# A change to a kernel

A Trainium2 kernel in Tile. Each change is traced through the code before it is run; then its result is given, and at the end why.

## The inputs

From the reference program:

~~~python
D_MODEL = 1024
BATCH = 1
SEQ = 256
DEPTH = 2
DEC_BATCH = 8
DEC_SEQ = 8
PAST_LEN = 2048
PAGE_SIZE = 128
GLA_HEADS = 4
GLA_DK = D_MODEL // 8
GLA_DV = D_MODEL // 4
GLA_GATE_RANK = 16
GLA_GATE_NORM = 16.0
GLA_CHUNK = 64
RWKV_HEAD = 64
RWKV_HEADS = D_MODEL // RWKV_HEAD
RWKV_WIDTH = RWKV_HEADS * RWKV_HEAD
RWKV_DECAY_LORA = 64
RWKV_A_LORA = 64
RWKV_G_LORA = 128
RWKV_GN_EPS = 64e-5
LRU_WIDTH = D_MODEL
LRU_BLOCKS = 8
LRU_BLOCK = LRU_WIDTH // LRU_BLOCKS
LRU_C = 8.0
CONV_W = 4
SSD_INNER = D_MODEL
SSD_HEADDIM = 64
SSD_HEADS = SSD_INNER // SSD_HEADDIM
SSD_GROUPS = 2
SSD_STATE = 128
SSD_CHUNK = 64
SSD_CONV_CH = SSD_INNER + 2 * SSD_GROUPS * SSD_STATE
D_FF = -(-8 * D_MODEL // (3 * 256)) * 256
NORM_EPS = 1e-6
GLA_COLS = 2 * GLA_HEADS * GLA_DK + 2 * GLA_HEADS * GLA_DV + GLA_GATE_RANK
RWKV_COLS = 3 * RWKV_WIDTH + RWKV_DECAY_LORA + RWKV_A_LORA + RWKV_G_LORA
IN0 = GLA_COLS + RWKV_COLS
MIX0 = GLA_HEADS * GLA_DV + RWKV_WIDTH
~~~

The reference program's inputs, by name, type and shape:

~~~text
x_prompt: float32 [1, 256, 1024]
x_sample: float32 [8, 8, 1024]
state_gla: float32 [8, 4, 128, 256]
state_rwkv: float32 [8, 16, 64, 64]
state_rwkv_shift: float32 [8, 3328]
state_lru: float32 [8, 1024]
state_lru_conv: float32 [8, 3, 1024]
state_ssd: float32 [8, 16, 64, 128]
state_ssd_conv: float32 [8, 3, 1536]
w_in0: float32 [1024, 6416]
gla_w_a2: float32 [16, 512]
gla_b_a: float32 [512]
gla_g_norm: float32 [256]
rwkv_mu: float32 [3328]
rwkv_w0: float32 [1024]
rwkv_w2: float32 [64, 1024]
rwkv_a0: float32 [1024]
rwkv_a2: float32 [64, 1024]
rwkv_g2: float32 [128, 1024]
rwkv_k_k: float32 [1024]
rwkv_k_a: float32 [1024]
rwkv_r_k: float32 [16, 64]
rwkv_ln_w: float32 [1024]
rwkv_ln_b: float32 [1024]
w_out0: float32 [2048, 1024]
w_in1: float32 [1024, 4624]
lru_conv_w: float32 [4, 1024]
lru_conv_b: float32 [1024]
lru_w_r: float32 [8, 128, 128]
lru_b_r: float32 [8, 128]
lru_w_i: float32 [8, 128, 128]
lru_b_i: float32 [8, 128]
lru_lambda: float32 [1024]
ssd_conv_w: float32 [4, 1536]
ssd_conv_b: float32 [1536]
ssd_dt_bias: float32 [16]
ssd_a_log: float32 [16]
ssd_d: float32 [16]
ssd_norm_w: float32 [1024]
w_out1: float32 [2048, 1024]
g_mix: float32 [2, 1024]
g_ffn: float32 [2, 1024]
w_ffn_gate: float32 [2, 1024, 2816]
w_ffn_up: float32 [2, 1024, 2816]
w_ffn_down: float32 [2, 2816, 1024]
g_final: float32 [1024]
~~~

## The kernel

This version passes the check below. Parts that the changes do not touch are left out, as marked.

~~~python
import math
from contextlib import ExitStack
import concourse.bass as bass
import concourse.tile as tile
from concourse import mybir
from concourse._compat import with_exitstack
from concourse.masks import make_identity
F32 = mybir.dt.float32
F32R = mybir.dt.float32r
I32 = mybir.dt.int32
AF = mybir.ActivationFunctionType
OP = mybir.AluOpType
AX = mybir.AxisListType
PSUM = bass.MemoryType.PSUM
P = 128
D = 1024
KD = 8
NP_ = 256
NS = 64
NT = 320
NB = 8
DFF = 2816
KF = DFF // P
R0 = 3088
GAMMA = math.exp(-0.5)
LNEXP = "natural_log_exp_and_others"
class Net:
    def __init__(self, ctx, tc, A, O):
        self.ctx, self.tc, self.nc, self.A, self.O = ctx, tc, tc.nc, A, O
        self.n = 0
        self.cst = ctx.enter_context(tc.tile_pool(name="cst", bufs=1))
        self.wp = ctx.enter_context(tc.tile_pool(name="wp", bufs=1))
        self.xp = ctx.enter_context(tc.tile_pool(name="xp", bufs=1))
        self.sp = ctx.enter_context(tc.tile_pool(name="sp", bufs=1))
        self.ps = ctx.enter_context(tc.tile_pool(name="ps", bufs=1, space=PSUM))
        self.dr = ctx.enter_context(tc.tile_pool(name="dr", bufs=1, space=bass.MemoryType.DRAM))
        self.NSP = 8
        self.wide, self.turn, self.nlo = False, 0, 0
        self.dq = self.nc.sync
        self.NACC, self.NMX, self.NBX = self.PS
    def nm(self, s):
        self.n += 1
        return f"{s}_{self.n}"
    def t(self, pool, shape, tag, bufs=1, dt=F32):
        bufs = self.BUFS.get(tag, bufs)
        return pool.tile(list(shape), dt, name=self.nm(tag), tag=tag, bufs=bufs)
    def acc(self):
        self.turn += 1
        return self.bx() if self.wide and self.turn % 5 in (1, 3) else self.t(self.ps, [P, 512], "acc", self.NACC)
    def mx(self):
        return self.t(self.ps, [P, 512], "mx", self.NMX)
    def bx(self):
        return self.t(self.ps, [P, 512], "bx", self.NBX) if self.NBX else self.mx()
    def traced(self):
        return self.nc.cur_bb.bb.instructions
    def after(self, start, ins):
        for i in self.traced()[start:]:
            if i.engine is not None:
                self.tc.add_manual_dep(i, ins.name, mybir.DependencyInfo(
                    mybir.DependencyClass.NoSync, mybir.DependencyReason.DATA), reason="order of the stages")
    def tables(self, name):
        t = self.traced()
        ins = next(i for i in reversed(t) if i.engine == mybir.EngineType.Activation)
        start = len(t)
        self.nc.scalar.preload_act_table_set(name)
        self.after(start, ins)
    def act(self, out, in_, f, scale=1.0, bias=None):
        if bias is None:
            self.nc.scalar.activation(out, in_, f, scale=scale)
        else:
            self.nc.scalar.activation(out, in_, f, scale=scale, bias=bias)
    def tt(self, out, a, b, op, eng=None):
        (eng or self.nc.vector).tensor_tensor(out, a, b, op=op)
    def stt(self, out, a, s, b, op0, op1):
        self.nc.vector.scalar_tensor_tensor(out, a, s, b, op0=op0, op1=op1)
    def mm(self, out, l, r, start=True, stop=True):
        self.nc.tensor.matmul(out, l, r, start=start, stop=stop)
    def tr(self, out, in_):
        k = in_.shape[0]
        self.nc.tensor.transpose(out, in_, self.ident[:k, :k])
    def sel(self, ap, pattern, base, cm, fill=0.0, op=None):
        self.nc.gpsimd.affine_select(out=ap, in_=ap, pattern=pattern, compare_op=op or OP.is_ge,
                                     fill=fill, base=base, channel_multiplier=cm)
# ... lines 84 to 100 left out
    def rows_in(self, out, rows):
        ps = self.mx()
        n = rows.shape[0]
        for r0 in range(0, n, P):
            k = min(P, n - r0)
            s = self.t(self.cst, [P, P], "rows", 3)
            self.dq.dma_start(out=s[:k], in_=rows[r0:r0 + k])
            self.tr(ps[:, r0:r0 + k], s[:k])
        self.nc.vector.tensor_copy(out, ps[:, :n])
    def rows_out(self, cols, *dst):
        n = cols.shape[1]
        for r0 in range(0, n, P):
            k = min(P, n - r0)
            ps = self.mx()
            self.tr(ps[:k, :P], cols[:, r0:r0 + k])
            s = self.t(self.cst, [P, P], "rows", 3)
            self.nc.vector.tensor_copy(s[:k], ps[:k, :P])
            for c0, rows in dst:
                lo, hi = max(r0, c0), min(r0 + k, c0 + rows.shape[0])
                if lo < hi:
                    self.dq.dma_start(out=rows[lo - c0:hi - c0], in_=s[lo - r0:hi - r0])
    def params(self, pool, tag, specs, dq=None):
        nc = self.nc
        rows = sum(s[2] for s in specs)
        raw = self.t(self.cst, [P, P], "rows", 3)
        at, r = {}, 0
# ... lines 127 to 130 left out
        ps = self.mx()
# ... lines 132 to 135 left out
    def spread(self, dst, src):
        self.nc.gpsimd.tensor_copy(dst[:, :, 0:8], src.rearrange("p (b t) -> p b t", t=8))
    def split(self, src, pool=False):
        s = self.t(self.sp, [P, 2, NT], "sp", self.NSP, F32R)
        self.act(s[:, 0, :], src, AF.Copy)
        self.tt(s[:, 1, :], src, s[:, 0, :].bitcast(F32), OP.subtract, self.nc.gpsimd if pool else None)
        return s
    def wraw(self, w, r0, nk, c0, nc_):
        raw = self.t(self.wp, [P, 8, P], "wraw", 3)
        self.nc.sync.dma_start(out=raw[:, :nk, :nc_],
                               in_=w[r0:r0 + nk * P, c0:c0 + nc_].rearrange("(k p) c -> p k c", p=P))
        return raw
    def wload(self, w, r0, nk, c0, nc_):
        raw = self.early.pop(0) if self.early else self.wraw(w, r0, nk, c0, nc_)
        res = []
        for k0 in range(0, nk, 4):
            n = min(4, nk - k0)
            hi, lo = (self.t(self.wp, [P, 4, P], t, 5, F32R)[:, :n, :nc_] for t in ("whi", "wlo"))
            r = raw[:, k0:k0 + n, :nc_]
            self.act(hi, r, AF.Copy)
            self.nlo += 1
            self.tt(lo, r, hi.bitcast(F32), OP.subtract, self.nc.gpsimd if not self.wide and self.nlo % self.PLO == 0 else None)
            res += [(hi[:, k], lo[:, k]) for k in range(n)]
        return res
    def lin(self, acc, w, r0, xs, c0, nc_=P, start=True, stop=True):
        n = len(xs)
        for k0 in range(0, n, 8):
            nk = min(8, n - k0)
            for k, (hi, lo) in enumerate(self.wload(w, r0 + k0 * P, nk, c0, nc_)):
                x = xs[k0 + k]
                a = start and k0 + k == 0
                z = stop and k0 + k == n - 1
                o = acc[:nc_, :NT]
                self.mm(o, hi, x[:, 0, :], a, False)
                self.mm(o, hi, x[:, 1, :], False, False)
                self.mm(o, lo, x[:, 0, :], False, z)
    def rstd(self, sq, n, eps, out):
        ps = self.mx()
        for i, s in enumerate(sq):
            self.mm(ps[:, :NT], self.ones, s, i == 0, i == len(sq) - 1)
        self.act(out, ps[:, :NT], AF.Ln, 1.0 / n, self.eps[eps])
        self.act(out, out, AF.Exp, -0.5)
    def sumsq(self, x, c, tmp, eng=None, tables=LNEXP):
        if c == 0:
            self.sq = []
        self.sq.append(tmp())
        self.act(self.sq[-1], x[:, c, :], AF.Square)
        if 0 < c < KD - 1:
            q = self.sq.pop()
            self.tt(self.sq[0], self.sq[0], q, OP.add, eng or self.nc.gpsimd)
        if c == KD - 2 and tables:
            self.tables(tables)
    def norm_r(self, sq=None):
        r = self.t(self.cst, [P, NT], "nr")
        self.rstd(sq or self.sq, D, 1e-6, r)
        return r
    def norm(self, tmp, x, g, r, room, first, when):
# ... lines 193 to 207 left out
        return h
    def proj(self, h, w, c0, n=P):
        a = self.acc()
        if h.first == 0:
            self.lin(a, w, 0, h.x, c0, n)
            return a[:n, :NT]
        h.first -= 1
        h.calls += 1
        self.lin(a, w, 0, h.raw, c0, n)
        t = h.tmp()[:n]
        self.tt(t, a[:n, :NT], h.r[:n], OP.mult)
        if h.calls == h.when:
            h.x = []
            for c in range(KD):
                y = self.t(self.sp, [P, NT], "hy", 2)
                self.stt(y, h.src[:, c, :], h.g[:, c:c + 1], h.r, OP.mult, OP.mult)
                h.x.append(self.split(y, c % 3 == 2 and not self.wide))
        return t
    def new_x(self):
        return self.t(self.xp, [P, KD, NT], "x")
    def load_x(self, pool):
        nc, A = self.nc, self.A
# ... lines 230 to 232 left out
        for hf in range(2):
# ... lines 234 to 240 left out
    def turn_x(self, raws):
        for c in range(KD):
            ps = self.acc()
            for g in range(3):
                r, n = raws[c // 4 * 3 + g]
                self.tr(ps[:, g * P:g * P + n], r[:n, c % 4 * P:(c % 4 + 1) * P])
            self.nc.vector.tensor_copy(self.x[:, c, :], ps[:, :NT])
    def ffn(self, layer, g, r, last=None, aside=None):
        nc, A = self.nc, self.A
        wg, wu, wd = (A[n][layer] for n in ('w_ffn_gate', 'w_ffn_up', 'w_ffn_down'))
        with self.tc.tile_pool(name=f"ffn{layer}", bufs=1, reuse_waits="tile") as p:
# ... lines 252 to 280 left out
    def out_proj(self, w, chunks, tmp, xd=None):
        for i in range(0, len(chunks), 8):
            xs = []
            for _, c in chunks[i:i + 8]:
                if c.tensor.name.startswith("gd"):
                    t = self.t(self.m0, [P, NT], "go", self.NGO)
                    self.nc.sync.dma_start(out=t, in_=c)
                    c = t
                xs.append(self.split(c))
            if xd is not None:
                self.x = self.new_x()
                self.nc.sync.dma_start(out=self.x, in_=xd)
                xd = None
            for m in range(KD):
                a = self.acc()
                self.lin(a, w, chunks[i][0], xs, m * P)
                self.tt(self.x[:, m, :], self.x[:, m, :], a[:, :NT], OP.add)
                if i + 8 >= len(chunks):
                    self.sumsq(self.x, m, tmp)
        return self.norm_r()
    def final(self, p, g):
        nc, O = self.nc, self.O
# ... lines 303 to 306 left out
        def chunk(c):
            y = self.t(p, [P, NT], "fy", 2)
            self.act(y, self.x[:, c, :], AF.Copy, g[:, c:c + 1])
            z = f.z = self.mx()
            for i, (c0, _) in enumerate(cols):
                self.tr(z[:, i * P:(i + 1) * P], y[:, c0:c0 + P])
            if c < KD - 1:
                nc.vector.tensor_copy(o[:, :, c * P:(c + 1) * P], z[:, :384].rearrange("p (i v) -> p i v", i=3))
# ... lines 315 to 335 left out
    def masks0(self, pool):
# ... lines 337 to 377 left out
        nc.gpsimd.memset(self.rst[:, NP_::8], 0.0)
    def mix_shift(self, acc, ch, dst):
        nc = self.nc
        m = self.prev[ch % 2]
        self.act(dst, acc, AF.Copy, self.omu[:, ch:ch + 1])
        self.act(m[:, 1:NT], acc[:, 0:NT - 1], AF.Copy, self.p0['mu'][:, ch:ch + 1])
        nc.vector.tensor_copy(self.shg[:, :, ch], acc[:, 255:NT:8])
        nc.gpsimd.tensor_copy(m[:, NP_::8], self.shT[:, :, ch])
        self.tt(dst, dst, m, OP.add, nc.gpsimd)
    def layer0(self):
        nc, A, O, tc = self.nc, self.A, self.O, self.tc
        with ExitStack() as cx:
            self.l0 = p = cx.enter_context(tc.tile_pool(name="l0", bufs=1, reuse_waits="tile"))
            self.m0 = cx.enter_context(tc.tile_pool(name="m0", bufs=1, reuse_waits="tile"))
# ... lines 392 to 419 left out
            W = A['w_in0']
# ... lines 421 to 431 left out
            G = self.gla_front(h, W)
# ... lines 433 to 448 left out
    def shift_out(self):
        v = lambda o: o.rearrange("b (c p) -> (b c) p", p=P)
        self.rows_out(self.shg.rearrange("p j c -> p (j c)"), (0, v(self.O[4])), (26, v(self.O[11])))
    PS = 3, 3, 2
    NG0, NGO = 7, 4
    PLO = 99999
    BUFS = {'AR': 2, 'BV': 2, 'wc': 2}
    def f1(self, role, bufs=1):
        return self.t(self.m0, [P, NT], role, bufs)
    def vp(self):
        return self.t(self.m0, [P, 384], "vp", 2)
    def b2(self):
        return self.t(self.m0, [P, 512], "b2", 4)
# ... lines 462 to 491 left out
    def rwkv_back(self, q):
        self.rwkv_sample(q)
        self.rwkv_inverse(q)
        self.rwkv_prompt(q)
        return self.rwkv_norm(q)
    def rwkv_pair(self, q, m, i, h, W, kr, kn):
# ... lines 498 to 504 left out
        for dst, ch in ((r, m), (v, 16 + m)):
# ... lines 506 to 508 left out
        self.dq.dma_start(out=wa[0:64], in_=self.A['rwkv_w2'][:, cs])
        self.dq.dma_start(out=wa[64:128], in_=self.A['rwkv_a2'][:, cs])
# ... lines 511 to 530 left out
        BK = self.t(self.m0, [P, 640], "BK", 2).rearrange("p (c a t) -> p c a t", c=5, a=2)
# ... lines 532 to 576 left out
    def solve(self, U, X, tmp, n):
        nc = self.nc
        r = U.shape[0]
        nc.gpsimd.memset(X, 0.0)
        Xf = X.rearrange("p a b -> p (a b)")
        nc.gpsimd.memset(Xf[:, 0::n + 1], 1.0)
        for i in range(n - 2, -1, -1):
            k = n - 1 - i
            t3 = tmp[:, :k * k].rearrange("p (c j) -> p c j", j=k)
            self.tt(t3, X[:, i + 1:, i + 1:].rearrange("p j c -> p c j"),
                    U[:, i, i + 1:].unsqueeze(1).to_broadcast([r, k, k]), OP.mult)
            nc.vector.tensor_reduce(X[:, i, i + 1:], t3, axis=AX.X, op=OP.add, negate=True)
    def rwkv_inverse_s(self, q):
# ... lines 590 to 592 left out
        U, X, T = t[:32, 512:576], t[:32, 576:640], t[:32, 640:704]
# ... lines 594 to 614 left out
    def rwkv_inverse(self, q):
        nc = self.nc
        A = self.t(self.m0, [P, 512], "UA", 1)
        T = self.t(self.m0, [P, 512], "T", 1)
        U = self.t(self.m0, [P, 16, 16], "U", 1)
        X = self.t(self.m0, [P, 16, 8], "X", 1)
# ... lines 621 to 654 left out
        DT = T[0:64].rearrange("p (h g t) -> p h g t", h=2, g=8)
# ... lines 656 to 704 left out
    def rwkv_sa(self, q, c, R):
        pair = [self.bx(), self.bx()]
        for m in range(2):
            for hh in range(2):
                hs = slice(hh * 64, hh * 64 + 64)
                self.mm(pair[hh][0:64, m * 64:m * 64 + 64], (q.Tt[hs, m, c, :] if c < 4 else q.Ts[hs, m, :]),
                        R[hs, m, :])
        for hh in range(2):
            hs, z = slice(hh * 64, hh * 64 + 64), pair[hh]
            self.act(q.SV[0:64, :, c, hs], z[0:64, :128].rearrange("p (m k) -> p m k", m=2), AF.Copy, -1.0)
    def rwkv_y(self, q, c, S):
        z = self.bx()
        for m in range(2):
            for hh in range(2):
                hs = slice(hh * 64, hh * 64 + 64)
                if S is not None:
                    self.mm(z[hs, m * 64:m * 64 + 64], S[hs, m, :], q.AR[hs, m, c, 1, :], m == 0, False)
        for m in range(2):
            for hh in range(2):
                hs = slice(hh * 64, hh * 64 + 64)
                self.mm(z[hs, m * 64:m * 64 + 64], q.SV[:, m, c, hs], q.G[:, m, c, hh, :], S is None and m == 0, m == 1)
        return z[:, :128].rearrange("p (m t) -> p m t", m=2)
    def rwkv_prompt(self, q):
        nc = self.nc
        S = None
        for c in range(4):
            R = q.BV[:, :, c, :]
            if c:
# ... lines 733 to 737 left out
                R = self.t(self.m0, [P, 2, 64], "rw", 2)
# ... lines 739 to 756 left out
            S = Sn
# ... lines 758 to 762 left out
        self.dq.dma_start(out=self.O[3][0, q.n * 4:q.n * 4 + 4].rearrange("h v k -> v h k"),
                            in_=o.rearrange("v (h k) -> v h k", k=64))
    def rwkv_sample(self, q):
        nc, A, O = self.nc, self.A, self.O
# ... lines 767 to 788 left out
        zz = z[:, :256].rearrange("p (m b a t) -> p m b a t", m=2, b=NB, a=2)
        RT = self.t(self.m0, [P, 2, 64], "rw", 2)
# ... lines 791 to 799 left out
        R = self.t(self.m0, [P, 2, 64], "rw", 2)
# ... lines 801 to 829 left out
    def rwkv_norm(self, q):
        nc, p0 = self.nc, self.p0
        yc, sq = (self.t(self.m0, [P, 2, NT], "fn", 2) for _ in range(2))
        for i in range(2):
            Y = q.BV[:, i].rearrange("p c t -> p (c t)")
# ... lines 835 to 878 left out
    def stack(self, src, first):
        t = self.g1_(F32R)
        v = t[:, :256].rearrange("p (b a t) -> p b a t", b=NB, a=4)
        hi, lo = (v[:, :, 0::2], v[:, :, 1::2]) if first else (v[:, :, 0:2], v[:, :, 2:4])
        s = src[:, NP_:NT].rearrange("p (b t) -> p b t", t=8)
        for a in range(2):
            self.act(hi[:, :, a], s, AF.Copy)
        for a in range(2):
            self.tt(lo[:, :, a], s, hi[:, :, 0].bitcast(F32), OP.subtract)
        return t
    def g1_(self, dt=F32):
        return self.t(self.m0, [P, NT], "gg", self.NG0, dt)
    def gla_front(self, h, W):
        nc, A, O, p0 = self.nc, self.A, self.O, self.p0
# ... lines 893 to 896 left out
        self.dq.dma_start(out=a2, in_=A['gla_w_a2'])
        self.act(al, self.proj(h, W, 2048, 16), AF.Copy)
        b = self.t(self.m0, [P, 4, NT], "gb")
        M = [self.g1_() for _ in range(4)]
# ... lines 901 to 914 left out
    def gla_head(self, i, G, h, W):
        nc, A, O = self.nc, self.A, self.O
# ... lines 917 to 929 left out
        QZ = self.QZ[i % 2]
# ... lines 931 to 938 left out
        PT = self.PT[i % 2]
# ... lines 940 to 973 left out
        S = [None]
# ... lines 975 to 987 left out
        self.dq.dma_start(out=O[2][0, i], in_=S[4])
        o = [self.t(self.m0, [P, NT], "go", self.NGO) for _ in range(2)]
        Z = [self.mx(), self.mx()]
# ... lines 991 to 1064 left out
    def masks1(self, pool):
        nc = self.nc
        self.mk1p, self.mk1s = self.t(pool, [P, 64], "mk1p"), self.t(pool, [64, 64], "mk1s")
        nc.gpsimd.memset(self.mk1p, 1.0)
        nc.gpsimd.memset(self.mk1s, 1.0)
        for b in (0, 64):
            self.sel(self.mk1p[b:b + 64], [[1, 64]], 0, -1)
        self.sel(self.mk1s, [[1, 64]], 0, -1)
        self.sel(self.mk1s.rearrange("p (b t) -> p b t", t=8), [[-8, 8], [0, 8]], 0, 1)
        self.last = []
        for r in (63, 127):
            t = self.t(pool, [P, P], f"last{r}")
            nc.gpsimd.memset(t, 1.0)
            self.sel(t, [[0, P]], -r, 1)
            self.sel(t, [[0, P]], r, -1)
            self.last.append(t)
        m = self.t(pool, [P, 4], "mk32")
        nc.gpsimd.memset(m, 1.0)
# ... lines 1083 to 1088 left out
        nc.gpsimd.memset(self.rs16[:, NP_::8], 0.0)
        self.idr1 = self.t(pool, [P, P], "idr1", 1, F32R)
        nc.vector.tensor_copy(self.idr1, self.ident)
    def g1(self, dt=F32):
        return self.t(self.m1, [P, NT], "g1", self.NG1, dt)
    LS, LM, CP, LC = 0, 0, 0, 0
    TB = 'n'
    CE_, NXP = 0, 3
    XC0, XCF, XC1 = 1, 3, 3
    ORD = 's0A4B'
    NG1, NS4, L1F, FF = 10, 13, 4, 4
    def s4(self):
        return self.t(self.m1, [P, 1024], "s4", self.NS4)
    def conv(self, acc, ch, n, w, b, st, out):
        nc = self.nc
        E = self.CE_ and nc.gpsimd or nc.vector
        tap = lambda j: w[:, j * n + ch:j * n + ch + 1]
        v = lambda t, m: t.rearrange("p (b j c) -> p b j c", j=3, c=n)[:, :, :, ch]
        x, y = self.cx[ch % 3], self.t(self.m1, [P, 347], "cy", self.NXP)
        xs, ys = (t[:, 259:].rearrange("p (b t) -> p b t", t=11) for t in (x, y))
        E.tensor_copy(xs[:, :, 0:3], v(st[0], 8))
        self.act(x[:, 3:259], acc[:, 0:NP_], AF.Copy)
        self.act(xs[:, :, 3:], acc[:, NP_:NT].rearrange("p (b t) -> p b t", t=8), AF.Copy)
        after = v(st[1], 9)
        nc.gpsimd.tensor_copy(after[:, 0:8], xs[:, :, 8:])
        nc.gpsimd.tensor_copy(after[:, 8], x[:, 256:259])
        self.act(y[:, :344], x[:, :344], AF.Identity, tap(0), b[:, ch:ch + 1])
        for j in (1, 2):
            self.stt(y[:, :344], x[:, j:j + 344], tap(j), y[:, :344], OP.mult, OP.add)
        self.stt(out[:, :NP_], x[:, 3:259], tap(3), y[:, :NP_], OP.mult, OP.add)
        self.stt(out[:, NP_:].rearrange("p (b t) -> p b t", t=8), xs[:, :, 3:], tap(3), ys[:, :, 0:8], OP.mult, OP.add)
    def conv_states(self, state, n, tag):
        st = self.t(self.l1, [P, 24 * n], tag + "i")
        self.rows_in(st, state.rearrange("b j (c p) -> (b j c) p", p=P))
        return st, self.t(self.l1, [P, 27 * n], tag + "o")
    def conv_out(self, st, n, prompt, sample):
        r = lambda o: o.rearrange("b j (c p) -> (b j c) p", p=P)
        self.rows_out(st[1], (0, r(sample)), (24 * n, r(prompt)))
    def layer1_prep(self, _):
        nc, A, O, tc = self.nc, self.A, self.O, self.tc
        p = self.l1
        rows = lambda n: A[n].rearrange("(n p) -> n p", p=P)
        flat = lambda n: A[n].rearrange("a (n p) -> (a n) p", p=P)
        p1 = self.params(p, "p1", [('lw', flat('lru_conv_w'), 32), ('lb', rows('lru_conv_b'), 8),
                                   ('br', A['lru_b_r'], 8), ('bi', A['lru_b_i'], 8),
                                   ('lam', rows('lru_lambda'), 8)])
        p1.update(self.params(p, "p2", [('sw', flat('ssd_conv_w'), 48), ('sb', rows('ssd_conv_b'), 12),
                                        ('nw', rows('ssd_norm_w'), 8)]))
        self.p1 = p1
# ... lines 1138 to 1141 left out
        nl, pl = self.t(p, [P, 8], "nl"), self.t(p, [P, 8], "pl")
        with tc.tile_pool(name="spl", bufs=1, reuse_waits="tile") as q:
            nc.vector.tensor_scalar(nl, p1['lam'], -1.0, None, op0=OP.mult)
            self.softplus(lambda r, n: self.t(q, [r, n], 'spl', 3), pl, nl)
        nc.vector.tensor_scalar(nl, pl, -4.0, None, op0=OP.mult)
        nc.vector.tensor_scalar(pl, pl, 4.0, None, op0=OP.mult)
        self.nl, self.pl = nl, pl
        v16 = self.t(p, [16, 2], "v16")
        for i, n in enumerate(('ssd_dt_bias', 'ssd_a_log')):
            self.dq.dma_start(out=v16[:, i:i + 1], in_=A[n].rearrange("(h a) -> h a", a=1))
        self.act(v16[:, 1:2], v16[:, 1:2], AF.Exp)
        nc.vector.tensor_scalar(v16[:, 1:2], v16[:, 1:2], -1.0, None, op0=OP.mult)
        self.v16 = v16
        self.dcol = self.t(p, [P, 8], "dcol")
        for hh in range(2):
            self.dq.dma_start(out=self.dcol[hh * 64:hh * 64 + 64],
                                in_=A['ssd_d'].rearrange("(m a) -> a m", a=2)[hh].partition_broadcast(64))
        self.lpad = self.conv_states(A['state_lru_conv'], 8, "lst")
        self.spad = self.conv_states(A['state_ssd_conv'], 12, "sst")
        self.lsT, self.lsg = self.t(p, [P, 8, 8], "lsT"), self.t(p, [P, 9, 8], "lsg")
        self.rows_in(self.lsT.rearrange("p b n -> p (b n)"), A['state_lru'].rearrange("b (n p) -> (b n) p", p=P))
    def layer1(self, r):
        nc, A, O, tc = self.nc, self.A, self.O, self.tc
        with ExitStack() as cx:
            self.m1 = cx.enter_context(tc.tile_pool(name="m1", bufs=1, reuse_waits="tile"))
            room = []
            for _ in range(8):
                room.append(self.t(self.m1, [P, 1024], "s4", self.NS4, F32R)[:, :640].rearrange("p (a t) -> p a t", a=2))
            h = self.norm(self.g1, self.x, self.g['m1'], r, lambda: room.pop(0), self.L1F, self.XC1 + 1)
            self.cx = [self.t(self.m1, [P, 347], f"cx{i}") for i in range(3)]
            for x in self.cx:
                nc.gpsimd.memset(x[:, 0:3], 0.0)
            W = A['w_in1']
            ssd, lru = [], []
            s = self.ssd_dt(h, W)
            for k in self.ORD:
                if k in '04':
                    lru += self.lru_front(int(k), h, W)
                elif k == 's':
                    self.ssd_front(s, h, W)
                else:
                    ssd += self.ssd_back(s, h, W, ("AB".index(k),), lambda n: self.lru_gate(n, lru[n], h, W))
            return self.out_proj(A['w_out1'], [(0, c) for c in lru] + [(1024, c) for c in ssd], self.g1)
    def lru_front(self, n0, h, W):
        nc, A, p1 = self.nc, self.A, self.p1
        E = self.t(self.m1, [P, 4, NT], "lre", 1)
        ai = []
        for k in range(4):
            n = n0 + k
            col = lambda t: t[:, n:n + 1]
            a = self.proj(h, W, 1024 + n * P)
            xc = self.g1()
            self.conv(a, n, 8, p1['lw'], p1['lb'], self.lpad, xc)
            th = []
            for nm_, b in (('lru_w_r', self.hbr), ('lru_w_i', self.hbi)):
                w = self.t(self.m1, [P, P], "lrw", 2)
                self.dq.dma_start(out=w, in_=A[nm_][n])
                z = self.mx()
                self.mm(z[:, :NT], w, xc)
                t = self.g1()
                self.act(t, z[:, :NT], AF.Tanh, 0.5, col(b))
                th.append(t)
            r, i = th
            av, e = self.g1(), E[:, k, :]
            self.act(av, r, AF.Exp, col(self.nl), col(self.nl))
            self.act(r, r, AF.Tanh, col(self.pl), col(self.pl))
            self.act(e, av, AF.Square)
            self.stt(e, e, 1.0, r, OP.add, OP.mult)
            self.stt(i, i, 1.0, xc, OP.add, OP.mult)
            ai.append((av, i))
        self.act(E, E, AF.Sqrt, 0.25)
        res = []
        for k in range(4):
            n = n0 + k
            av, i = ai[k]
            self.tt(i, i, E[:, k, :], OP.mult, nc.gpsimd)
            t8 = self.t(self.m1, [P, 8], "t8", 2)
            self.tt(t8, av[:, NP_::8], self.lsT[:, :, n], OP.mult)
            self.tt(i[:, NP_::8], i[:, NP_::8], t8, OP.add)
            nc.vector.memset(av[:, NP_::8], 0.0)
            hs = self.t(self.l1, [P, NT], "mo", 8)
            nc.vector.tensor_tensor_scan(hs, av, i, 0.0, op0=OP.mult, op1=OP.add)
            nc.vector.tensor_copy(self.lsg[:, :, n], hs[:, 255:NT:8])
            res.append(hs)
        return res
    def lru_gate(self, n, hs, h, W):
        x, s = self.g1(), self.g1()
        self.act(x, self.proj(h, W, n * P), AF.Copy)
        self.act(s, x, AF.Square)
        self.stt(s, s, 1.0 / 0.044715, x, OP.add, OP.mult)
        self.act(s, s, AF.Tanh, 0.044715 * math.sqrt(2.0 / math.pi))
        self.stt(s, s, 1.0, x, OP.add, OP.mult)
        self.stt(hs, s, 0.5, hs, OP.mult, OP.mult)
    def layer1_states(self, _):
        O = self.O
        self.conv_out(self.lpad, 8, O[6], O[13])
        self.conv_out(self.spad, 12, O[8], O[15])
        v = lambda o: o.rearrange("b (n p) -> (b n) p", p=P)
        self.rows_out(self.lsg.rearrange("p j n -> p (j n)"), (0, v(O[5])), (8, v(O[12])))
    def ssd_dt(self, h, W):
        nc, A, O, p1 = self.nc, self.A, self.O, self.p1
        q = type("Ssd", (), {})()
        pl = self.m1
        R = self.t(pl, [96, NT], "R3")
# ... lines 1246 to 1249 left out
        ps = self.mx()
# ... lines 1251 to 1257 left out
        ps = self.mx()
# ... lines 1259 to 1276 left out
        csd, ecd, dwd = (self.t(self.dr, s, n) for s, n in (([5, 16, 64], "csd"), ([16, NT], "ecd"), ([16, NS], "dwd")))
        self.dq.dma_start(out=csd.rearrange("c h t -> h c t"), in_=cs.rearrange("h (c t) -> h c t", t=64))
        self.dq.dma_start(out=ecd, in_=ec)
        self.dq.dma_start(out=dwd, in_=dw)
        q.L = [self.s4().rearrange("p (h t) -> p h t", t=64) for _ in range(2)]
        q.Ls = self.s4()[:64].rearrange("p (h t) -> p h t", t=64)
        for c2 in range(2):
            for g in range(2):
                self.dq.dma_start(out=q.L[g][c2 * 64:c2 * 64 + 64].rearrange("p h t -> p (h t)"),
                                    in_=csd[2 * g + c2].rearrange("h t -> (h t)").partition_broadcast(64))
        self.dq.dma_start(out=q.Ls.rearrange("p h t -> p (h t)"),
                            in_=csd[4].rearrange("h t -> (h t)").partition_broadcast(64))
        q.CE, q.DW = self.t(pl, [P, 8, NT], "CE"), self.t(pl, [P, 8, NS], "DW")
        for m in range(8):
            for hh in range(2):
                r = slice(hh * 64, hh * 64 + 64)
                self.dq.dma_start(out=q.CE[r, m, :], in_=ecd[2 * m + hh].partition_broadcast(64))
                self.dq.dma_start(out=q.DW[r, m, :], in_=dwd[2 * m + hh].partition_broadcast(64))
        ps = self.mx()
        for g, n in ((0, P), (1, P), (2, 64)):
            self.tr(ps[:n, g * 96:g * 96 + 96], R[:, g * P:g * P + n])
        TK = self.t(pl, [P, 3, 96], "TK")
        nc.vector.tensor_copy(TK[:, 0:2], ps[:, :192].rearrange("p (g c) -> p g c", g=2))
        nc.vector.tensor_copy(TK[:64, 2], ps[:64, 192:288])
        ps = self.mx()
        for c in range(4):
            self.mm(ps[:, c * 16:c * 16 + 16], self.last[c % 2], TK[:, c // 2, 32:48])
        dec = self.t(pl, [P, 4, 16], "dec")
        self.act(dec, ps[:, :64].rearrange("p (c h) -> p c h", c=4), AF.Exp)
        for x, tk, r in ((q.L[0], TK[:, 0, 32:48], P), (q.L[1], TK[:, 1, 32:48], P), (q.Ls, TK[:64, 2, 32:48], 64)):
            self.tt(x, x, tk.unsqueeze(2).to_broadcast([r, 16, 64]), OP.subtract, self.LS and nc.gpsimd)
            (nc.gpsimd if self.LM else nc.vector).tensor_scalar(x, x, 0.0, None, op0=OP.min)
            self.act(x, x, AF.Exp)
        q.TK, q.dec = TK, dec
        return q
    def ssd_front(self, q, h, W):
        nc, A, O, p1 = self.nc, self.A, self.O, self.p1
        pl, TK, dec = self.m1, q.TK, q.dec
        def silu(ch, pool, tag, bufs):
            a = self.proj(h, W, 3072 + ch * P)
            y = self.g1()
            self.conv(a, ch, 12, p1['sw'], p1['sb'], self.spad, y)
            o = self.t(pool, [P, NT], tag, bufs)
            self.act(o, y, AF.Silu)
            return o
        B, q.C = [], []
        for gr in range(2):
            B.append(silu(8 + gr, pl, "bc", 4))
            q.C.append(silu(10 + gr, pl, "bc", 4))
        for gr in range(2):
            z = self.mx()
            for c in range(4):
                o = slice((c % 2) * 64, (c % 2) * 64 + 64)
                t = slice(c * 64, c * 64 + 64)
                self.mm(z[o, (c // 2) * 64:(c // 2) * 64 + 64], B[gr][:, t], q.C[gr][:, t])
            self.mm(z[0:64, 128:192], B[gr][:, NP_:], q.C[gr][:, NP_:])
            cb = self.g1()
            hs = slice(gr * 8, gr * 8 + 8)
            for g in range(2):
                self.tt(cb[:, g * 64:g * 64 + 64], z[:, g * 64:g * 64 + 64], self.mk1p, OP.mult)
                self.tt(q.L[g][:, hs], q.L[g][:, hs], cb[:, g * 64:g * 64 + 64].unsqueeze(1).to_broadcast([P, 8, 64]),
                        OP.mult, self.LC and nc.gpsimd)
            self.tt(cb[:64, 128:192], z[:64, 128:192], self.mk1s, OP.mult)
            self.tt(q.Ls[:, hs], q.Ls[:, hs], cb[:64, 128:192].unsqueeze(1).to_broadcast([64, 8, 64]), OP.mult,
                    self.LC and nc.gpsimd)
        BT = self.t(pl, [P, 2, 2, P], "BT")
        z = self.mx()
        for gr in range(2):
            for g in range(2):
                self.tr(z[:, (gr * 2 + g) * P:(gr * 2 + g + 1) * P], B[gr][:, g * P:(g + 1) * P])
        self.act(BT, z.rearrange("p (a g s) -> p a g s", a=2, g=2), AF.Copy)
        q.Bx = []
        for gr in range(2):
            s = self.stack1(B[gr][:, NP_:], False)
            z = self.t(self.ps, [P, 512], "mx", self.NMX, F32R)
            for g in range(2):
                nc.tensor.transpose(z[:, g * P:(g + 1) * P], s[:, g * P:(g + 1) * P], self.idr1)
            x = self.t(pl, [P, 2, 4, P], "Bx", 2, F32R)
            b = self.g1()
            self.act(b[:, :256], z[:, :256].bitcast(F32), AF.Copy)
            for g in range(2):
                self.tt(x[:, g], b[:, g * P:(g + 1) * P].unsqueeze(1).to_broadcast([P, 4, P]),
                        self.mk32.unsqueeze(2).to_broadcast([P, 4, P]), OP.mult, nc.gpsimd)
            q.Bx.append(x)
        q.xs = [silu(m, pl, "xs", 8) for m in range(8)]
        q.XD = [self.s4().rearrange("p (h e) -> p h e", e=64) for _ in range(3)]
        XW = [self.s4().rearrange("p (h e) -> p h e", e=64) for _ in range(2)]
        for g, n in ((0, P), (1, P), (2, 64)):
            for hf in range(2):
                z = self.mx()
                for m in range(4):
                    self.tr(z[:n, m * P:(m + 1) * P], q.xs[hf * 4 + m][:, g * P:g * P + n])
                hs = slice(hf * 8, hf * 8 + 8)
                self.tt(q.XD[g][:n, hs], z[:n].rearrange("p (h e) -> p h e", e=64),
                        TK[:n, g, hs].unsqueeze(2).to_broadcast([n, 8, 64]), OP.mult)
                if g < 2:
                    self.tt(XW[g][:, hs], q.XD[g][:, hs],
                            TK[:, g, 64 + hf * 8:72 + hf * 8].unsqueeze(2).to_broadcast([P, 8, 64]), OP.mult,
                            nc.gpsimd)
        q.S = [None]
        for c2 in range(2):
            new = [self.s4().rearrange("p (h e) -> p h e", e=64) for _ in range(2)]
            for gr in range(2):
                pair = [self.mx(), self.mx()]
                hs = slice(gr * 8, gr * 8 + 8)
                for x in range(2):
                    r = slice(x * 64, x * 64 + 64)
                    self.mm(pair[x], BT[r, gr, c2, :], XW[c2][r, hs].rearrange("p h e -> p (h e)"))
                for x in range(2):
                    c, S, zz = 2 * c2 + x, new[x], pair[x].rearrange("p (h e) -> p h e", e=64)
                    if c:
                        old = new[0] if x else q.S[-1]
                        self.tt(S[:, hs], old[:, hs], dec[:, c, hs].unsqueeze(2).to_broadcast([P, 8, 64]), OP.mult,
                                nc.gpsimd)
                        self.tt(S[:, hs], S[:, hs], zz, OP.add)
                    else:
                        self.act(S[:, hs], zz, AF.Copy)
            q.S += new
        S = q.S.pop()
        o = self.s4().rearrange("p (m s) -> p m s", m=8)
        for hf in range(2):
            z = self.mx()
            for m in range(4):
                mm_ = hf * 4 + m
                self.tr(z[:, m * P:(m + 1) * P], S[:, 2 * mm_:2 * mm_ + 2].rearrange("p h e -> p (h e)"))
            self.act(o[:, hf * 4:hf * 4 + 4], z.rearrange("p (m s) -> p m s", m=4), AF.Copy)
        self.dq.dma_start(out=O[7][0].rearrange("(m a) e s -> (a e) m s", a=2), in_=o)
        return q
    def stack1(self, s, first):
        t = self.g1(F32R)
        v = t[:, :256].rearrange("p (b a t) -> p b a t", b=NB, a=4)
        hi, lo = (v[:, :, 0::2], v[:, :, 1::2]) if first else (v[:, :, 0:2], v[:, :, 2:4])
        s = s.rearrange("p (b t) -> p b t", t=8)
        for a in range(2):
            self.act(hi[:, :, a], s, AF.Copy)
        for a in range(2):
            self.tt(lo[:, :, a], s, hi[:, :, 0].bitcast(F32), OP.subtract)
        return t
    def ssd_back(self, q, h, W, groups, aside=None):
        out = []
        for gr in groups:
            ys, ss = [], None
            q.CZ = self.t(self.m1, [P, 8, 32], "cz", 1)
            self.nc.gpsimd.memset(q.CZ, 0.0)
            self.spread(q.CZ, q.C[gr][:, NP_:])
            for m in range(gr * 4, gr * 4 + 4):
                y = self.ssd_pair(q, m, h, W)
                ys.append(y)
                if aside:
                    aside(m)
                sq = self.g1()
                self.act(sq, y, AF.Square)
                if ss is None:
                    ss = sq
                else:
                    self.tt(ss, ss, sq, OP.add, self.nc.gpsimd)
            r = self.g1()
            if 's' in self.TB:
                self.tables(LNEXP)
            self.rstd([ss], 512, 1e-5, r)
            for m, y in zip(range(gr * 4, gr * 4 + 4), ys):
                self.stt(y, y, self.p1['nw'][:, m:m + 1], r, OP.mult, OP.mult)
            out += ys
        return out
    def ssd_pair(self, q, m, h, W):
        nc, A, O = self.nc, self.A, self.O
        gr = m // 4
        N = self.s4().rearrange("p (b s) -> p b s", b=NB)
        self.dq.dma_start(out=N, in_=A['state_ssd'][:, 2 * m:2 * m + 2].rearrange("b a e s -> (a e) b s"))
        T = self.s4().rearrange("p (b s) -> p b s", b=NB)
        for hf in range(2):
            z = self.mx()
            for b in range(4):
                self.tr(z[:, b * P:(b + 1) * P], N[:, hf * 4 + b, :])
            self.act(T[:, hf * 4:hf * 4 + 4], z.rearrange("p (b s) -> p b s", b=4), AF.Copy)
        I = self.mx()
        for c in range(1, 4):
            self.mm(I[:, c * 64:c * 64 + 64], q.S[c][:, 2 * m:2 * m + 2].rearrange("p h e -> p (h e)"),
                    q.C[gr][:, c * 64:c * 64 + 64], c == 1, False)
        z = self.mx()
        for hf in range(2):
            for b in range(4):
                self.mm(z[32 * b:32 * b + 32, hf * P:(hf + 1) * P], q.CZ[:, hf * 4 + b, :], T[:, hf * 4 + b, :],
                        hf == 0, hf == 1)
        yt = self.g1()
        self.act(yt[:, :256], z[:, :256], AF.Copy)
        for hf in range(2):
            c0 = NP_ + hf * 32
            self.mm(I[:, c0:c0 + 32], yt[:, hf * P:(hf + 1) * P], self.pick.rearrange("p b t -> p (b t)"), False, hf == 1)
        E, F = self.mx(), self.mx()
        for hh in range(2):
            o = slice(hh * 64, hh * 64 + 64)
            hd = 2 * m + hh
            for c in range(4):
                r = slice((c % 2) * 64, (c % 2) * 64 + 64)
                self.mm((E, F)[c % 2][o, c * 64:c * 64 + 64], q.XD[c // 2][r, hd, :], q.L[c // 2][r, hd, :])
            self.mm(E[o, NP_:NT], q.XD[2][:64, hd, :], q.Ls[:, hd, :])
        xw = self.g1()
        self.tt(xw[:, :NS], q.xs[m][:, NP_:], q.DW[:, m, :], OP.mult)
        y = q.xs[m]
        t = self.g1()
        self.tt(t[:, 64:NT], I[:, 64:NT], q.CE[:, m, 64:NT], OP.mult)
        d = self.dcol[:, m:m + 1]
        nc.vector.tensor_scalar(y[:, 0:64], q.xs[m][:, 0:64], d, None, op0=OP.mult)
        self.stt(y[:, 64:NT], q.xs[m][:, 64:NT], d, t[:, 64:NT], OP.mult, OP.add)
        v = lambda x, a, n: x[:, :NT].rearrange("p (c t) -> p c t", t=64)[:, a:a + 2 * n - 1:2, :]
        self.tt(v(y, 0, 3), v(y, 0, 3), v(E, 0, 3), OP.add)
        self.tt(v(y, 1, 2), v(y, 1, 2), v(F, 1, 2), OP.add)
        s = self.stack1(xw[:, :NS], True)
        z = self.t(self.ps, [P, 512], "mx", self.NMX, F32R)
        for g in range(2):
            nc.tensor.transpose(z[:, g * P:(g + 1) * P], s[:, g * P:(g + 1) * P], self.idr1)
        st = self.g1(F32R)
        self.act(st[:, :256], z[:, :256], AF.Copy)
        for g in range(2):
# ... lines 1492 to 1497 left out
        self.dq.dma_start(out=O[14][:, 2 * m:2 * m + 2].rearrange("b a e s -> (a e) b s"), in_=N)
# ... lines 1499 to 1504 left out
def body(ctx, tc, A, O):
    n = Net(ctx, tc, A, O)
    with tc.tile_pool(name="xin", bufs=1) as p:
# ... lines 1508 to 1517 left out
    n.l1 = ctx.enter_context(tc.tile_pool(name="l1", bufs=1, reuse_waits="tile"))
# ... lines 1519 to 1521 left out
_INS = ['x_prompt', 'x_sample', 'state_gla', 'state_rwkv', 'state_rwkv_shift', 'state_lru', 'state_lru_conv',
# ... lines 1523 to 1527 left out
_OUTS = [(1, 256, 1024), (8, 8, 1024),
         (1, 4, 128, 256), (1, 16, 64, 64), (1, 3328), (1, 1024), (1, 3, 1024), (1, 16, 64, 128), (1, 3, 1536),
         (8, 4, 128, 256), (8, 16, 64, 64), (8, 3328), (8, 1024), (8, 3, 1024), (8, 16, 64, 128), (8, 3, 1536)]
def kernel(**inputs):
# ... lines 1532 to 1535 left out
    arrays, A, O = {}, {}, []
    for name in _INS:
        a = _np.ascontiguousarray(inputs[name])
        arrays[f"in_{name}_dram"] = a
        A[name] = nc.dram_tensor(f"in_{name}_dram", a.shape, mybir.dt.from_np(a.dtype), kind="ExternalInput").ap()
    for i, shape in enumerate(_OUTS):
        O.append(nc.dram_tensor(f"out_{i}_dram", shape, F32, kind="ExternalOutput").ap())
# ... lines 1543 to 1547 left out
~~~

## The check

Each version is built for the chip and then run in the instruction-level simulator with its race detector on. The run must end, and the outputs must be finite and agree with the reference within bounds. A version can fail by a data race, a semaphore race, a deadlock, NaN or inf, wrong values, a read of memory that it has not written, or a refusal by the build. The simulator fills memory that was never written with NaN and refuses most reads of bytes that still belong to an earlier tile. Tile gives a tile its slot at its first write; tiles of one tag take their slots in the order in which the code first writes them, while other ready work may be reordered; a deadlock over slots is found when the kernel is built.

## Change 1, to the kernel above

~~~diff
--- before.py
+++ after.py
@@ -1095,7 +1095,7 @@
     TB = 'n'
     CE_, NXP = 0, 3
     XC0, XCF, XC1 = 1, 3, 3
-    ORD = 's0A4B'
+    ORD = 's0At4B'
     NG1, NS4, L1F, FF = 10, 13, 4, 4
     def s4(self):
         return self.t(self.m1, [P, 1024], "s4", self.NS4)
@@ -1179,6 +1179,9 @@
                     lru += self.lru_front(int(k), h, W)
                 elif k == 's':
                     self.ssd_front(s, h, W)
+                    self.ssd_half(s, 0, h, W)
+                elif k == 't':
+                    self.ssd_half(s, 1, h, W)
                 else:
                     ssd += self.ssd_back(s, h, W, ("AB".index(k),), lambda n: self.lru_gate(n, lru[n], h, W))
             return self.out_proj(A['w_out1'], [(0, c) for c in lru] + [(1024, c) for c in ssd], self.g1)
@@ -1309,37 +1312,22 @@
             self.act(x, x, AF.Exp)
         q.TK, q.dec = TK, dec
         return q
+    def ssd_in(self, h, W, ch, pool, tag, bufs):
+        a = self.proj(h, W, 3072 + ch * P)
+        y = self.g1()
+        self.conv(a, ch, 12, self.p1['sw'], self.p1['sb'], self.spad, y)
+        o = self.t(pool, [P, NT], tag, bufs)
+        self.act(o, y, AF.Silu)
+        return o
     def ssd_front(self, q, h, W):
-        nc, A, O, p1 = self.nc, self.A, self.O, self.p1
-        pl, TK, dec = self.m1, q.TK, q.dec
-        def silu(ch, pool, tag, bufs):
-            a = self.proj(h, W, 3072 + ch * P)
-            y = self.g1()
-            self.conv(a, ch, 12, p1['sw'], p1['sb'], self.spad, y)
-            o = self.t(pool, [P, NT], tag, bufs)
-            self.act(o, y, AF.Silu)
-            return o
-        B, q.C = [], []
+        nc, pl = self.nc, self.m1
+        silu = lambda *a: self.ssd_in(h, W, *a)
+        q.B, q.C = [], []
+        B = q.B
         for gr in range(2):
             B.append(silu(8 + gr, pl, "bc", 4))
             q.C.append(silu(10 + gr, pl, "bc", 4))
-        for gr in range(2):
-            z = self.mx()
-            for c in range(4):
-                o = slice((c % 2) * 64, (c % 2) * 64 + 64)
-                t = slice(c * 64, c * 64 + 64)
-                self.mm(z[o, (c // 2) * 64:(c // 2) * 64 + 64], B[gr][:, t], q.C[gr][:, t])
-            self.mm(z[0:64, 128:192], B[gr][:, NP_:], q.C[gr][:, NP_:])
-            cb = self.g1()
-            hs = slice(gr * 8, gr * 8 + 8)
-            for g in range(2):
-                self.tt(cb[:, g * 64:g * 64 + 64], z[:, g * 64:g * 64 + 64], self.mk1p, OP.mult)
-                self.tt(q.L[g][:, hs], q.L[g][:, hs], cb[:, g * 64:g * 64 + 64].unsqueeze(1).to_broadcast([P, 8, 64]),
-                        OP.mult, self.LC and nc.gpsimd)
-            self.tt(cb[:64, 128:192], z[:64, 128:192], self.mk1s, OP.mult)
-            self.tt(q.Ls[:, hs], q.Ls[:, hs], cb[:64, 128:192].unsqueeze(1).to_broadcast([64, 8, 64]), OP.mult,
-                    self.LC and nc.gpsimd)
-        BT = self.t(pl, [P, 2, 2, P], "BT")
+        BT = q.BT = self.t(pl, [P, 2, 2, P], "BT")
         z = self.mx()
         for gr in range(2):
             for g in range(2):
@@ -1358,50 +1346,56 @@
                 self.tt(x[:, g], b[:, g * P:(g + 1) * P].unsqueeze(1).to_broadcast([P, 4, P]),
                         self.mk32.unsqueeze(2).to_broadcast([P, 4, P]), OP.mult, nc.gpsimd)
             q.Bx.append(x)
-        q.xs = [silu(m, pl, "xs", 8) for m in range(8)]
-        q.XD = [self.s4().rearrange("p (h e) -> p h e", e=64) for _ in range(3)]
-        XW = [self.s4().rearrange("p (h e) -> p h e", e=64) for _ in range(2)]
+        q.xs = []
+        q.XD, q.XW, q.S = ([self.s4().rearrange("p (h e) -> p h e", e=64) for _ in range(n)] for n in (3, 2, 4))
+    def ssd_half(self, q, gr, h, W):
+        nc, O, TK, dec = self.nc, self.O, q.TK, q.dec
+        hs = slice(gr * 8, gr * 8 + 8)
+        z = self.mx()
+        for c in range(4):
+            o = slice((c % 2) * 64, (c % 2) * 64 + 64)
+            t = slice(c * 64, c * 64 + 64)
+            self.mm(z[o, (c // 2) * 64:(c // 2) * 64 + 64], q.B[gr][:, t], q.C[gr][:, t])
+        self.mm(z[0:64, 128:192], q.B[gr][:, NP_:], q.C[gr][:, NP_:])
+        cb = self.g1()
+        hs = slice(gr * 8, gr * 8 + 8)
+        for g in range(2):
+            self.tt(cb[:, g * 64:g * 64 + 64], z[:, g * 64:g * 64 + 64], self.mk1p, OP.mult)
+            self.tt(q.L[g][:, hs], q.L[g][:, hs], cb[:, g * 64:g * 64 + 64].unsqueeze(1).to_broadcast([P, 8, 64]),
+                    OP.mult, self.LC and nc.gpsimd)
+        self.tt(cb[:64, 128:192], z[:64, 128:192], self.mk1s, OP.mult)
+        self.tt(q.Ls[:, hs], q.Ls[:, hs], cb[:64, 128:192].unsqueeze(1).to_broadcast([64, 8, 64]), OP.mult,
+                self.LC and nc.gpsimd)
+        q.xs += [self.ssd_in(h, W, m, self.m1, "xs", 8) for m in range(gr * 4, gr * 4 + 4)]
         for g, n in ((0, P), (1, P), (2, 64)):
-            for hf in range(2):
-                z = self.mx()
-                for m in range(4):
-                    self.tr(z[:n, m * P:(m + 1) * P], q.xs[hf * 4 + m][:, g * P:g * P + n])
-                hs = slice(hf * 8, hf * 8 + 8)
-                self.tt(q.XD[g][:n, hs], z[:n].rearrange("p (h e) -> p h e", e=64),
-                        TK[:n, g, hs].unsqueeze(2).to_broadcast([n, 8, 64]), OP.mult)
-                if g < 2:
-                    self.tt(XW[g][:, hs], q.XD[g][:, hs],
-                            TK[:, g, 64 + hf * 8:72 + hf * 8].unsqueeze(2).to_broadcast([P, 8, 64]), OP.mult,
-                            nc.gpsimd)
-        q.S = [None]
-        for c2 in range(2):
-            new = [self.s4().rearrange("p (h e) -> p h e", e=64) for _ in range(2)]
-            for gr in range(2):
-                pair = [self.mx(), self.mx()]
-                hs = slice(gr * 8, gr * 8 + 8)
-                for x in range(2):
-                    r = slice(x * 64, x * 64 + 64)
-                    self.mm(pair[x], BT[r, gr, c2, :], XW[c2][r, hs].rearrange("p h e -> p (h e)"))
-                for x in range(2):
-                    c, S, zz = 2 * c2 + x, new[x], pair[x].rearrange("p (h e) -> p h e", e=64)
-                    if c:
-                        old = new[0] if x else q.S[-1]
-                        self.tt(S[:, hs], old[:, hs], dec[:, c, hs].unsqueeze(2).to_broadcast([P, 8, 64]), OP.mult,
-                                nc.gpsimd)
-                        self.tt(S[:, hs], S[:, hs], zz, OP.add)
-                    else:
-                        self.act(S[:, hs], zz, AF.Copy)
-            q.S += new
-        S = q.S.pop()
-        o = self.s4().rearrange("p (m s) -> p m s", m=8)
-        for hf in range(2):
             z = self.mx()
             for m in range(4):
-                mm_ = hf * 4 + m
-                self.tr(z[:, m * P:(m + 1) * P], S[:, 2 * mm_:2 * mm_ + 2].rearrange("p h e -> p (h e)"))
-            self.act(o[:, hf * 4:hf * 4 + 4], z.rearrange("p (m s) -> p m s", m=4), AF.Copy)
-        self.dq.dma_start(out=O[7][0].rearrange("(m a) e s -> (a e) m s", a=2), in_=o)
-        return q
+                self.tr(z[:n, m * P:(m + 1) * P], q.xs[gr * 4 + m][:, g * P:g * P + n])
+            self.tt(q.XD[g][:n, hs], z[:n].rearrange("p (h e) -> p h e", e=64),
+                    TK[:n, g, hs].unsqueeze(2).to_broadcast([n, 8, 64]), OP.mult)
+            if g < 2:
+                self.tt(q.XW[g][:, hs], q.XD[g][:, hs],
+                        TK[:, g, 64 + gr * 8:72 + gr * 8].unsqueeze(2).to_broadcast([P, 8, 64]), OP.mult, nc.gpsimd)
+        for c2 in range(2):
+            pair = [self.mx(), self.mx()]
+            for x in range(2):
+                r = slice(x * 64, x * 64 + 64)
+                self.mm(pair[x], q.BT[r, gr, c2, :], q.XW[c2][r, hs].rearrange("p h e -> p (h e)"))
+            for x in range(2):
+                c, zz = 2 * c2 + x, pair[x].rearrange("p (h e) -> p h e", e=64)
+                S = q.S[c]
+                if c:
+                    self.tt(S[:, hs], q.S[c - 1][:, hs], dec[:, c, hs].unsqueeze(2).to_broadcast([P, 8, 64]), OP.mult,
+                            nc.gpsimd)
+                    self.tt(S[:, hs], S[:, hs], zz, OP.add)
+                else:
+                    self.act(S[:, hs], zz, AF.Copy)
+        o = self.s4()[:, :512].rearrange("p (m s) -> p m s", m=4)
+        z = self.mx()
+        for m in range(4):
+            self.tr(z[:, m * P:(m + 1) * P], q.S[3][:, gr * 8 + 2 * m:gr * 8 + 2 * m + 2].rearrange("p h e -> p (h e)"))
+        self.act(o, z.rearrange("p (m s) -> p m s", m=4), AF.Copy)
+        self.dq.dma_start(out=O[7][0][hs].rearrange("(m a) e s -> (a e) m s", a=2), in_=o)
     def stack1(self, s, first):
         t = self.g1(F32R)
         v = t[:, :256].rearrange("p (b a t) -> p b a t", b=NB, a=4)
@@ -1451,7 +1445,7 @@
             self.act(T[:, hf * 4:hf * 4 + 4], z.rearrange("p (b s) -> p b s", b=4), AF.Copy)
         I = self.mx()
         for c in range(1, 4):
-            self.mm(I[:, c * 64:c * 64 + 64], q.S[c][:, 2 * m:2 * m + 2].rearrange("p h e -> p (h e)"),
+            self.mm(I[:, c * 64:c * 64 + 64], q.S[c - 1][:, 2 * m:2 * m + 2].rearrange("p h e -> p (h e)"),
                     q.C[gr][:, c * 64:c * 64 + 64], c == 1, False)
         z = self.mx()
         for hf in range(2):
~~~

### Trace

1. The diff, hunk by hunk.
 - `ORD` becomes `'s0At4B'`, so a stage `t` stands between `A` and `4`.
 - `layer1`: `s` also calls `ssd_half(s, 0, ...)`; `t` calls `ssd_half(s, 1, ...)`.
 - `silu` becomes the method `ssd_in`: tags "g1", "cy", "bc", "xs", PSUM acc.
 - `ssd_front` keeps the four "bc" tiles, BT and Bx, and names `q.XD`, `q.XW`, `q.S` (3, 2, 4 tiles of tag "s4").
 - `ssd_half`: the CB product, the four `xs`, XD/XW, states and O[7] output for heads `gr * 8` to `gr * 8 + 8`; tags "mx", "g1", "s4".
 - `ssd_pair`: `q.S[c]` becomes `q.S[c - 1]`.

2. Stage order and names. Half 0 runs inside `s`, before `0` and `A`; half 1 runs before `B`. `A` uses m = 0..3, whose `q.xs[0:4]` exist after half 0; its `aside` reads `lru[0]` to `lru[3]`, made by `0`. `q.B`, `q.C`, `q.BT` are set in `ssd_front`, and `q.TK`, `q.dec` in `ssd_dt`. Every name is bound before use.

3. State index. Formerly `q.S` was `[None, S0, S1, S2]` after the pop, so `q.S[c]` for c = 1, 2, 3 gave S0, S1, S2. It is now `[S0, S1, S2, S3]` and `q.S[c - 1]` gives the same three. In a half, c = 0 writes `S[:, hs]` by `act`, and c = 1..3 read `q.S[c - 1][:, hs]`, written in the step before. The index agrees.

4. Output slice. `O[7][0][hs]` has shape (8, 64, 128); rearranged it is 128 x 4 x 128, and `o` is `[:, :512]` viewed as 4 x 128. For gr = 1, m = 3 the heads are 14 and 15. Both halves together cover 16 heads once. Shapes close.

5. Does `A` spoil data that half 1 needs? `ssd_pair` overwrites `q.xs[m]` for m = 0..3 only; half 1 transposes `q.xs[4]` to `q.xs[7]`, which it creates itself. L and Ls are masked per `hs`, and pairs 0..3 read heads 0..7, multiplied in half 0. CZ is made from `q.C[0]`, complete since `ssd_front`. No value is lost. New operands: `q.XW` is written on gpsimd from SBUF XD and TK, and the PSUM `zz` is read by vector and scalar only. The Trainium skill's PSUM page bars GpSimd from PSUM; nothing here crosses that.

6. Small tags. "bc": 4 tiles, 4 slots. "xs": 8 tiles, 8 slots. "Bx": 2 and 2. "g1" in a half: `cb` plus one `y` at a time, within 10. "mx" in a half: at most a pair, within `PS = 3, 3, 2`, so NMX is 3.

7. Tag "s4": how many tiles live across stage `A`? `NS4` is 13, and `BUFS` has no "s4" entry. The eight `room` tiles come first; `norm` is left out, but `proj` stops using `h.raw` after `h.first` calls. In the best case all eight are free by then. Then:
 - `q.L[0]`, `q.L[1]`, `q.Ls`: 3 tiles, read in pairs up to m = 7.
 - `q.XD`: 3 tiles, read up to m = 7, with heads 8..15 written in half 1.
 - `q.XW`: 2 tiles, heads 0..7 written in half 0, heads 8..15 written and read in half 1.
 - `q.S`: 4 tiles; S[3] is written by half 1 and read for its O[7] output.
 All twelve are first written in half 0 or earlier, and all have accesses in half 1 or later. A tile is released only after all its accessors, so twelve slots stay held through `A`.

8. The old count at this point: XW's last access was in `ssd_front`, S3 was popped, and `o` ended with its DMA. That left 3 + 3 + 3 = 9 held and 4 free, enough for two pairs of N and T. The new count leaves 13 - 12 = 1.

9. First trip through the free slot. Half 0's `o` is the thirteenth tile; its DMA ends and the slot returns. In pair m = 0, `N = self.s4()` is first written by the load from `state_ssd` and takes that slot. `T = self.s4()` is first written by `self.act(T[:, hf * 4:hf * 4 + 4], ...)`, and there is no fourteenth slot.

10. Can N give its slot to T? The T copies read PSUM tiles transposed from N, so N itself need not outlive those transposes; but N is read last by `dma_start(out=O[14]..., in_=N)`. Its update lies partly in left-out lines 1492-1497; the printed DMA alone places the release after everything written to N. The question is whether that DMA can run before T is written.

11. Test through "mx", 3 slots, first written in code order. The two `z` tiles of the T loop take two slots and are released only by the T copies. `I` takes the third. The next `z`, for the CZ products, waits for a slot from the first two, and also reads T. Then come E, F and the `z` for `nc.tensor.transpose(... s ...)`, in that order. That last `z` yields `st`, which precedes the left-out update of N. Whether the hidden lines use `st` is not shown, but early release of N would require the output DMA to skip the state update built just above it; `st` has no other printed reader. So N's release waits on the later `z`, which waits on T.

12. Can half 1 run early and free XW or S[3]? Its instructions are independent of T by data, and other ready work may be reordered. But its XW writes come from XD, which comes from `z = self.mx()`, an "mx" tile later than all of pair 0's in tag order. Those cannot be first written before the stuck `z`. XW and S[3] therefore stay held. L, XD and S[0..2] are needed by later pairs, behind the same tag.

13. Weighing. Indices, names and shapes hold. The slot account fails on every order: twelve held, N takes the thirteenth, and T waits for a release that itself waits on T. This is met in pair 0 of stage `A`, and a slot cycle is found when the kernel is built, before any value can be compared. The forecast is a deadlock over "s4".

Verdict before the run: it deadlocks (chance of passing: 4 in 100).

### Result

The version deadlocked.

~~~text
DeadlockException: Deadlock detected!
Tile cz_2297_11355 (needed by I-11356, InstMemset from kernel.py::1414) is waiting for a slot of tag 'cz' of pool 'm1' (bufs=1); all of that tag's slots are held by cz_2050_10162.
Tile s4_2052_10167 (needed by I-10173, InstActivation from kernel.py::69) is waiting for a slot of tag 's4' of pool 'm1' (bufs=13); all of that tag's slots are held by s4_1851_9267, s4_1852_9268, s4_1853_9269, s4_1925_9607, s4_1926_9608, s4_1927_9609, s4_1928_9610, s4_1929_9611, s4_1930_9612, s4_1931_9613, s4_1932_9614, s4_1933_9615, s4_2051_10165.
Tile lrw_2252_11174 (needed by I-11175, InstDMACopy from kernel.py::1201) is waiting for a slot of tag 'lrw' of pool 'm1' (bufs=2); all of that tag's slots are held by lrw_2237_11109, lrw_2240_11115.
Tile bx_2140_10597 (needed by I-10608, InstMatmult from kernel.py::77) is waiting for a slot of tag 'bx' of pool 'ps' (bufs=2); all of that tag's slots are held by bx_2067_10240, bx_2099_10398.
Tile acc_2163_10716 (needed by I-10727, InstMatmult from kernel.py::77) is waiting for a slot of tag 'acc' of pool 'ps' (bufs=3); all of that tag's slots are held by acc_2076_10280, acc_2108_10438, acc_2131_10557.
Tile whi_2176_10763 (needed by I-10765, InstActivation from kernel.py::69) is waiting for a slot of tag 'whi' of pool 'wp' (bufs=5); all of that tag's slots are held by whi_2142_10600, whi_2144_10604, whi_2165_10719, whi_2167_10723, whi_2174_10759.
Tile wraw_2202_10921 (needed by I-10922, InstDMACopy from kernel.py::145) is waiting for a slot of tag 'wraw' of pool 'wp' (bufs=3); all of that tag's slots are held by wraw_2173_10757, wraw_2184_10823, wraw_2193_10872.
If the tiles on a line above must be live at the same time, raise bufs= for their tag or give some of them another tag.
  line 1537, in kernel: with tile.TileContext(nc) as tc:
~~~

## Trying a fix

Steps 7 to 11 found it: `s4_1851` to `s4_1853` are L and Ls, `s4_1925` to `s4_1933` are XD, XW and S, `s4_2051` is N; T, `s4_2052`, is fourteenth of 13. XW and S[3] need only last one half, so each half should create them.

~~~diff
--- before.py
+++ after.py
@@ -1348,7 +1348,9 @@
             q.Bx.append(x)
         q.xs = []
-        q.XD, q.XW, q.S = ([self.s4().rearrange("p (h e) -> p h e", e=64) for _ in range(n)] for n in (3, 2, 4))
+        q.XD, q.S = ([self.s4().rearrange("p (h e) -> p h e", e=64) for _ in range(3)] for _ in range(2))
     def ssd_half(self, q, gr, h, W):
         nc, O, TK, dec = self.nc, self.O, q.TK, q.dec
+        q.XW = [self.s4().rearrange("p (h e) -> p h e", e=64) for _ in range(2)]
+        q.S[3:] = [self.s4().rearrange("p (h e) -> p h e", e=64)]
         hs = slice(gr * 8, gr * 8 + 8)
         z = self.mx()
~~~

Nine "s4" tiles now stay live through `A`, leaving four for two pairs of N and T, as in the passing version. Each half needs at most 9 + 2 + 1 + 1 = 13. No head of XW or S[3] crosses from one half to the other, and no slot is added. The remaining risk is a later wait, in half 1 or stage `4`, that the first deadlock hid; the printed counts show none. Chance of passing: 87 in 100.

The patched version passed the check.

The run confirms the patch: the build ends without a slot cycle and the outputs agree, though the patched version was not run on a chip. It cures the fault and keeps the split. It gives up early slots for half 1, whose XW, last state and `o` now share the four spare slots with the N and T tiles of `A`. Raising `NS4` is another place, but whether the space suffices is not shown.

## Why change 1 failed

The deciding rule is that a tile's slot comes back only after all of the tile's accesses; it is the release rule that step 7 applies, and the list of holders in the message bears it out. In the first kernel XW was finished within `ssd_front` and the last state was last read there, by the transposes for its output, so four slots could be free for the first pair.

On a chip. The build stops while the instructions are being ordered, so no program exists and nothing reaches a chip.

The trace in hindsight. Right cause: steps 7 to 9 decided it, and the run of the patched version bears out the count. Step 7's best case, that the eight `room` tiles are free by then, is settled, since none is among the holders. Steps 10 and 11 rested on the left-out update of N; N is listed as a holder, which fits, though the message does not print what holds it. No `mx` line is printed; that fits step 11, where the next `z` also reads T and so is not yet ready.

To carry over. When a stage is split so that another stage runs between its halves, recount each shared tag with every tile whose accesses fall on both sides, and add as many of the middle stage's own tiles of that tag as must be live at once before comparing with bufs.
